# A change to a kernel

A Trainium2 kernel in raw Bass. Each change is traced through the code before it is run; then its result is given, and at the end why.

## The inputs

From the reference program:

~~~python
D_MODEL = 1024
BATCH = 1
SEQ = 256
DEPTH = 2
DEC_BATCH = 1
DEC_SEQ = 64
PAST_LEN = 256
CHUNK = 64
Q_BLOCK = 128
EPS = 1e-6
NEG_INF = -1e30
H_A = 4
DK_A = 32
DV_A = 64
GLA_RANK = 16
GLA_TAU = 16.0
H_D = 4
DK_D = 64
DV_D = 128
H_R = 4
DK_R = 64
DV_R = 64
ROPE_BASE = 10000.0
D_FF = 2816
W_GLA = H_A * DV_A
W_DIFF = H_D * DV_D
W_RET = H_R * DV_R
D_MIX = W_GLA + W_DIFF + W_RET
IN_SPLITS = (GLA_RANK, H_A * DK_A, H_A * DK_A, W_GLA, W_GLA,
             2 * H_D * DK_D, 2 * H_D * DK_D, W_DIFF,
             H_R * DK_R, H_R * DK_R, W_RET, W_RET)
D_IN = 3344
kernel_name = 'hymba_gla_diff_retention_macaron_step'
_drawn_inputs = setup_inputs
def setup_inputs(seed: int = 0) -> dict:
    key = jax.random.key(seed)
    ks = jax.random.split(key, 24)
    f32 = jnp.float32
    def nrm(k, shape, scale):
        return jax.random.normal(k, shape, f32) * scale
    def gain(k, shape):
        return 1.0 + 0.05 * jax.random.normal(k, shape, f32)
    return {
        'x_prompt': nrm(ks[0], (BATCH, SEQ, D_MODEL), 1.0),
        'x_sample': nrm(ks[1], (DEC_BATCH, DEC_SEQ, D_MODEL), 1.0),
        'cache_diff_k': nrm(ks[2], (DEPTH, DEC_BATCH, PAST_LEN, H_D, 2 * DK_D), 1.0),
        'cache_diff_v': nrm(ks[3], (DEPTH, DEC_BATCH, PAST_LEN, H_D, DV_D), 1.0),
        'state_gla': nrm(ks[4], (DEPTH, DEC_BATCH, H_A, DK_A, DV_A), 1.0),
        'state_ret': nrm(ks[5], (DEPTH, DEC_BATCH, H_R, DK_R, DV_R), 1.0),
        'ffn1_norm_pre': gain(ks[6], (DEPTH, D_MODEL)),
        'ffn1_w_up': nrm(ks[7], (DEPTH, D_MODEL, 2 * D_FF), D_MODEL ** -0.5),
        'ffn1_w_down': nrm(ks[8], (DEPTH, D_FF, D_MODEL), D_FF ** -0.5),
        'ffn1_norm_post': gain(ks[9], (DEPTH, D_MODEL)),
        'mix_norm_pre': gain(ks[10], (DEPTH, D_MODEL)),
        'w_in': nrm(ks[11], (DEPTH, D_MODEL, D_IN), D_MODEL ** -0.5),
        'w_gla_a2': nrm(ks[12], (DEPTH, GLA_RANK, H_A * DK_A), GLA_RANK ** -0.5),
        'b_gla_a': nrm(ks[13], (DEPTH, H_A * DK_A), 0.1),
        'gla_norm': gain(ks[14], (DEPTH, H_A, DV_A)),
        'diff_lambda': nrm(ks[15], (DEPTH, 4, DK_D), 0.1),
        'diff_subln': gain(ks[16], (DEPTH, DV_D)),
        'ret_norm': gain(ks[17], (DEPTH, H_R, DV_R)),
        'w_out': nrm(ks[18], (DEPTH, D_MIX, D_MODEL), D_MIX ** -0.5),
        'mix_norm_post': gain(ks[19], (DEPTH, D_MODEL)),
        'ffn2_norm_pre': gain(ks[20], (DEPTH, D_MODEL)),
        'ffn2_w_up': nrm(ks[21], (DEPTH, D_MODEL, 2 * D_FF), D_MODEL ** -0.5),
        'ffn2_w_down': nrm(ks[22], (DEPTH, D_FF, D_MODEL), D_FF ** -0.5),
        'ffn2_norm_post': gain(ks[23], (DEPTH, D_MODEL)),
    }
def setup_inputs(seed=0):
    import zlib
    import numpy as np
    out = dict(_drawn_inputs(seed))
    spreads = {}
    factors = {'diff_lambda': 3.473}
    for name, (base, spread) in spreads.items():
        noise = np.random.default_rng([zlib.crc32(name.encode()), seed]).standard_normal(out[name].shape)
        drawn = base * np.exp(spread * noise) if base else spread * noise
        out[name] = jnp.asarray(drawn.astype(out[name].dtype))
    for name, factor in factors.items():
        out[name] = (out[name] * factor).astype(out[name].dtype)
    return out
~~~

## The kernel

This version passes the check below. Parts that the changes do not touch are left out, as marked.

~~~python
from contextlib import ExitStack
import numpy as np
import concourse.bass as bass
from concourse import mybir
F32 = mybir.dt.float32
F32R = mybir.dt.float32r
U8 = mybir.dt.uint8
ACT = mybir.ActivationFunctionType
ALU = mybir.AluOpType
AX = mybir.AxisListType
P = 128
DEPTH, D, D_FF, D_IN = 2, 1024, 2816, 3344
# ... lines 13 to 17 left out
EPS = 1e-6
RANK, H, DK_A, DV_A, DK_D, DV_D, DK_R, DV_R = 16, 4, 32, 64, 64, 128, 64, 64
C_BIAS, C_GLA, C_ATT, C_RET, C_LAM, C_ATT1, C_MAPS = 0, 1, 3, 4, 6, 7, 8
PARAMS = 6 * KD + 9
ROW_B = 6 * 2 * KD
ROW_GLA, ROW_ATT, ROW_RET = ROW_B + 2, ROW_B + 6, ROW_B + 8
ROWS = ROW_B + 12
AHEAD_OUT = {3: (6,), 4: (7,), 5: (8, 9), 6: (10,)}
THIRD = ((0, 8), (8, 15), (15, 22))
N_UP, N_DOWN, N_MIX, N_OUT = 2 * KF, 3 * KD, 27, KD
U_F1, U_MIX = 0, N_UP + N_DOWN
U_OUT = U_MIX + N_MIX
U_F2 = U_OUT + N_OUT
UNITS = U_F2 + N_UP + N_DOWN
SLOTS = 6
X_IN_BANK = (4, 5, 7)
Y_BANK = (0, 1, 4, 5, 7, 2)
G_F1, G_MIX = 0, KF + KD
G_OUT = G_MIX + N_MIX
G_F2 = G_OUT + N_OUT
GROUPS = G_F2 + KF + KD
GK, GQ, GV, RQ, RK, RV, GR, RG = 0, 1, 2, 4, 6, 8, 22, 24
DQ, DKK, DV = (10, 13, 16, 19), (11, 14, 17, 20), (12, 15, 18, 21)
NZ = 22
PLACE = [sum(j not in DQ for j in range(i)) for i in range(26)]
W_IN_TILE = (1, 0, 2, 3, 18, 19, 20, 21, 22, 23, 6, 10, 14, 7, 11, 15, 8, 12, 16, 9, 13, 17, 4, 5, 24, 25)
ROW_AT = {0: (0, 0, 2), 1: (0, 2, 2), 2: (0, 4, 1), 6: (64, 0, 2), 7: (64, 2, 2), 3: (64, 4, 1)}
SQUARE_PAIRS = ((0, 6), (1, 7), (2, 3))
HEAD_ROWS = 5
HEAD_ORDER = (2, 3, 0, 1, 4, 6, 5, 7)
LATE_HI = (2, 3)
SPREAD_BANK = (3, 5, 4, 5, 4, 5, 4, 5)
STAT_OF = {"b": 4, "c": 5}
STAT_BANK = {"b": 4, "c": 6}
LEVELS = (128, 64, 32, 16, 8, 4, 2, 1, 0)
SPLITS = DKK + DV + (GV, GV + 1, RV, RV + 1)
ATT = [(h, b) for h in range(H) for b in range(3)]
# ... lines 55 to 60 stand in the diff
G_PRIOR = tuple(max([w for w in range(v) if G_BANK[w] == G_BANK[v]], default=None) for v in range(N_MIX))
def tile_steps(v, *cuts):
    at = (0,) + cuts + (KD,)
    return [("part", v, a, b) for a, b in zip(at, at[1:])]
P8 = {v: tile_steps(v, 4) for v in range(OPENING, N_MIX)}
# ... lines 66 to 77 stand in the diff
    + [("att_t", 0), ("att_s", 2), ("att_a", 1)] + P8[17][:1] + [("att_o", 0), ("ret_o", 0)] + P8[17][1:]
    + [("ret_o", 1), ("att_t", 1), ("att_s", 3), ("att_a", 2)] + P8[18][:1] + [("att_o", 1), ("ret_mu", 0)] + P8[18][1:]
    + [("ret_mu", 1), ("att_t", 2), ("att_s", 4), ("att_a", 3)] + P8[19][:1] + [("att_o", 2), ("tok", 1)] + P8[19][1:]
    + [("att_t", 3), ("tok", 5), ("att_s", 5), ("att_a", 4)] + P8[20][:1] + [("att_o", 3)] + P8[20][1:]
    + [("att_t", 4), ("att_s", 6), ("att_a", 5)] + P8[21][:1] + [("att_o", 4), ("tok", 2)] + P8[21][1:]
    + [("att_t", 5), ("squares", "g"), ("att_s", 7), ("att_a", 6)] + P8[22][:1] + [("att_o", 5), ("tok", 6)] + P8[22][1:]
    + [("att_t", 6), ("att_s", 8), ("att_a", 7)] + P8[23][:1] + [("att_o", 6), ("tok", 3), ("squares", "a")] + P8[23][1:]
    + [("att_t", 7), ("att_s", 9), ("att_a", 8), ("stat", "a"), ("root", "a")] + P8[24][:1] + [("att_o", 7)] + P8[24][1:]
    + [("att_t", 8), ("att_s", 10), ("att_a", 9), ("tok", 7)] + P8[25][:1] + [("att_o", 8), ("squares", "b")] + P8[25][1:]
    + [("att_t", 9), ("att_s", 11), ("att_a", 10)] + P8[26][:1]
    + [("att_o", 9), ("spread", 2), ("spread", 3), ("att_a", 11)] + P8[26][1:]
    + [("att_t", 10), ("hi", 2), ("hi", 3), ("stat", "b"), ("root", "b"), ("lo", 2), ("lo", 3), ("att_o", 10), ("att_t", 11), ("gates", 0), ("gates", 1),
       ("out", 0), ("spread", 0), ("spread", 1), ("att_o", 11), ("lo", 0), ("lo", 1), ("squares", "c"), ("out", 1), ("spread", 4),
       ("spread", 6), ("out", 2), ("lo", 4), ("stat", "c"), ("root", "c"), ("lo", 6), ("out", 3), ("spread", 5), ("spread", 7),
       ("out", 4), ("lo", 5), ("lo", 7), ("ahead",), ("out", 5), ("out", 6), ("out", 7)]
)
def milestones():
    pe, act, dve, pool = ["kct0", "kct1"], ["kct0", "kct1"], [], []
    for kind, *arg in SCHEDULE:
        n = arg[0] if arg else None
        if kind in ("tok", "ret_kt"):
            pe.append(f"{kind}{n}")
            act.append(f"{kind}{n}")
        elif kind == "logit":
            pe.append("logit")
            act += ["abs", "softplus"]
            dve.append("minus")
        elif kind == "decay":
            dve.append("decay")
        elif kind == "weight":
            act.append(f"weight{n}")
            pool.append(f"qk{n}")
            if n < 6:
                pool.append(f"dist{n + 2}")
# ... lines 112 to 119 stand in the diff
        elif kind == "ketok":
            pe.append("ketok")
            act.append("ketok")
        elif kind == "rot":
            dve.append(f"rot{n}")
        elif kind in ("gla_o", "ret_s", "ret_o"):
            pe.append(f"{kind}{n}")
            dve.append(f"{kind}{n}")
        elif kind == "ret_mu":
            pe.append(f"ret_mu{n}")
            dve.append(f"ret_xc{n}")
        elif kind == "ret_dec":
            dve.append("ret_dec")
        elif kind == "att_s":
            pe.append(f"att_s{n}")
            dve.append(f"att_max{n}")
            act.append(f"att_e{n}")
        elif kind == "att_a":
            dve.append(f"att_a{n}")
        elif kind == "att_t":
            pe.append(f"att_t{n}")
            act.append(f"att_t{n}")
        elif kind == "att_o":
            pe.append(f"att_o{n}")
            if n % 3 == 2:
                act.append(f"att_o{n}")
                dve.append(f"att_o{n}")
        elif kind == "squares":
            act.append(f"squares_{n}")
        elif kind == "stat":
            pe.append(f"ms_{n}")
        elif kind == "root":
            if n == "a":
                act.append("sqrt_a")
                dve.append("inv_a")
            else:
                dve.append(f"var_{n}")
# ... lines 157 to 167 left out
READER = {"tok": ("act", "tok"), "ret_kt": ("act", "ret_kt"), "ketok": ("act", "ketok"), "ret_s": ("dve", "ret_s"),
# ... lines 169 to 171 left out
def constants():
    parts, at = [], {}
    def add(name, a):
        at[name] = (sum(x.shape[1] for x in parts), a.shape[1])
# ... lines 176 to 189 left out
    lg = np.log(1.0 - 2.0 ** (-5.0 - np.arange(H)))
# ... lines 191 to 196 left out
    for h in range(H):
# ... lines 198 to 207 left out
    for j, (q, (half, c, w)) in enumerate(ROW_AT.items()):
        for h in range(w):
            rows = slice(h * P // w, (h + 1) * P // w)
# ... lines 211 to 222 left out
    return np.concatenate(parts, axis=1), at, np.concatenate(masks, axis=1).astype(np.uint8)
def build(nc, ins, outs, table_at):
    ctx = ExitStack()
    with ctx:
# ... lines 227 to 285 left out
        scores_r = nc.alloc_sbuf_tensor_at("scores_r", [P, H, 4, P], F32, offset=z0 + 4 * PLACE[DV[2]] * T)
        assert 4 * P * H <= (NZ - PLACE[DV[2]]) * T and 2 * KD <= PLACE[DKK[3]]
        rv_tok = place("rv_tok", [P, 3, 256])
        rk_tok = place("rk_tok", [P, 3, 256])
        dk_tok = place("dk_tok", [P, 3, H, P])
        dv_tok = place("dv_tok", [P, 3, H, P])
        gv_tok = place("gv_tok", [P, 3, 256])
        gk_tok = place("gk_tok", [P, 3, P])
        scores = place("scores", [P, H, 4, P])
        probs = place("probs", [P, 2, 4 * P])
        near = probs[:, :, :].rearrange("p s c -> p (s c)")[:, 0:H * 3 * 64].rearrange("p (h c) -> p h c", h=H)
        probs_t = place("probs_t", [P, 3, P])
        kc_at = here[0]
        kc_t = place("kc_t", [P, H, PAST])
        st_raw = nc.alloc_sbuf_tensor_at("st_raw", [P, 2, 512], F32, offset=kc_at)
        assert ffn_end <= kc_at and 2 * 512 <= H * PAST
        vc = place("vc", [P, 2, H * P])
# ... lines 303 to 323 left out
        kc_raw = nc.alloc_sbuf_tensor_at("kc_raw", [P, 2, H * P], F32, offset=base + 4 * (KD + KD // 2) * T)
        assert 2 * H * P <= KD // 2 * T
        ps = ctx.enter_context(nc.psum_tensor("ps", [P, 8, 512], F32))
        ps_g, ps_m = ps[:, 0:4, :], ps[:, 4:8, :]
        ps_stat, ps_rs = ps[:, 6, :], ps[:, 7, :]
        x_out = const[:, table_at["cos"][0]:table_at["cos"][0] + 3 * D].rearrange("p (i c) -> p i c", i=3)
        def half(i, hf):
            return i, slice(hf * 512, hf * 512 + 512)
# ... lines 332 to 380 left out
        def mark(who, instruction, name):
            reached[who] = reached[who] % len(MILESTONES[who]) + 1
            assert place_of[who][name] == reached[who], (who, name, MILESTONES[who][reached[who] - 1])
            instruction.then_inc(mix[who], 1)
        def after(e, l, who, name):
            e.wait_ge(mix[who], l * len(MILESTONES[who]) + place_of[who][name])
# ... lines 387 to 393 left out
        def _(sp):
# ... lines 395 to 413 left out
            for k in range(KD):
                if k % 2 == 0:
                    c = slice(k * P, (k + 2) * P)
# ... lines 417 to 436 left out
            sp.dma_start(lam_in[:, :, :, :].rearrange("p l a b -> p (l a b)"),
                         ins["diff_lambda"].rearrange("(o l) a b -> o (l a b)", o=1).broadcast_to([P, DEPTH * 4 * DK_D])
                         ).then_inc(lam_loaded, 16)
            for l in range(DEPTH):
                ffn(l, U_F1, ins["ffn1_w_up"], ins["ffn1_w_down"], 1 if l == 0 else 0)
                sp.wait_ge(w_used, l * UNITS + U_MIX + 1)
                sp.dma_start(low_rank(raw[slot(l, U_MIX)], 0), columns(ins["w_in"], l, slice(0, RANK))
                             ).then_inc(raw_in[slot(l, U_MIX)], 16)
                for v in range(1, N_MIX):
                    c = RANK + W_IN_TILE[v - 1] * P
                    load(l, U_MIX + v, slot(l, U_MIX + v), columns(ins["w_in"], l, slice(c, c + P)), KD)
# ... lines 448 to 453 left out
                for v in range(N_OUT):
                    load(l, U_OUT + v, slot(l, U_OUT + v), columns(ins["w_out"], l, slice(v * P, v * P + P)), KD)
# ... lines 456 to 471 left out
        def hi(act, l, u, i=0):
            if u >= UNITS:
                l, u = l + 1, u - UNITS
            if l < DEPTH:
                s, cols = slot(l, u), blocks_of(u) * P
                act.wait_ge(raw_in[s], 16 * i + landed(l, u))
                if u == U_MIX:
                    act.activation(low_rank(w_h[s], 0), low_rank(raw[s], 0), ACT.Copy).then_inc(w_hi, 1)
                else:
                    act.activation(w_h[s][:, 0:cols], raw[s][:, 0:cols], ACT.Copy).then_inc(w_hi, 1)
# ... lines 482 to 492 left out
        def _(pool):
# ... lines 494 to 511 left out
            def dist(l, n):
                c = LEVELS[n]
                cols = slice(0, T_P if c >= 64 else T)
                after(pool, l, "pool", f"qk{n - 2}")
                v = decay[:, cols].rearrange("p (b c) -> p b c", c=2 * c)
                mark("pool", pool.tensor_tensor(wgt[n % 2][:, cols].rearrange("p (b c) -> p b c", c=2 * c), v,
                                                v[:, :, c - 1:c].broadcast_to([P, v.shape[1], 2 * c]), ALU.subtract), f"dist{n}")
            def qk(l, n):
                cols = slice(0, T_P if LEVELS[n] >= 64 else T)
                after(pool, l, "act", f"weight{n}")
                if n >= 2:
                    after(pool, l, "pe", f"level{n - 2}")
# ... lines 524 to 530 left out
            for l in range(DEPTH):
# ... lines 532 to 535 left out
                if l == 0:
# ... lines 537 to 541 left out
                    for g in range(0, P, 32):
                        rows = slice(g, g + HEAD_ROWS)
# ... lines 544 to 559 left out
                for h in range(H):
# ... lines 561 to 569 left out
                pool.memset(near[:, :, :], 0.0)
                after(pool, l, "pe", "kct1")
                then_pass(pool)
                for b, t in ((0, 0), (1, 64), (2, 0)):
                    i = pool.memset(scores[:, :, b, t:t + 64], 0.0)
                i.then_inc(mem_set, 1)
                for kind, *arg in SCHEDULE:
                    n = arg[0] if arg else None
                    if kind == "weight":
# ... lines 579 to 581 left out
                    elif kind == "tok" and n == 7:
# ... lines 583 to 614 left out
        def _(pe):
            pe.sem_inc(w_used, SLOTS)
            def product(out, s, blk, xh, xl, first, last):
                w = slice(blk * P, blk * P + P)
# ... lines 619 to 670 left out
            def stat_x(l, m):
                pe.wait_ge(x_sum, l * 3 + m + 1)
                pe.matmul(ps_stat[:, 0:T], C("ones").broadcast_to([P, P]), ssum[:, :], start=True, stop=True).then_inc(x_stat, 1)
# ... lines 674 to 683 left out
            def gla_state_begin(l):
                pe.wait_ge(evac, l * GROUPS + G_OUT + 5)
                after(pe, l, "act", "ketok")
                pe.matmul(ps[:, 4, 0:256], gk_tok[:, 0, :], gv_tok[:, 0, :], start=True, stop=False)
            def states(l):
# ... lines 689 to 694 left out
                for j in range(2):
                    c = slice(j * P, (j + 1) * P)
# ... lines 697 to 702 left out
            def spread(l, m):
# ... lines 704 to 708 left out
                for i in range(3):
                    at = 64 if i == 2 else 0
                    mm = pe.matmul(ps_rs[:, TOK[i] + at:TOK[i] + P], inv[:, i:i + 1].broadcast_to([P, P]), C("ident")[:, at:P],
# ... lines 712 to 761 left out
            def turn_past_keys(l):
                pe.wait_ge(past_keys_in, (l + 1) * 16)
                for n in range(2):
                    for h in range(H):
                        mm = pe.transpose(ps_m[:, n, h * P:(h + 1) * P], kc_raw[:, n, h * P:(h + 1) * P], C("ident"))
# ... lines 767 to 780 left out
            def first_block(t, k):
                g, q = t % 2, t // 2
                return slice((k % 2 * 4 + g * 2 + q) * P, (k % 2 * 4 + g * 2 + q + 1) * P)
# ... lines 784 to 797 left out
            def first_opening():
# ... lines 799 to 804 left out
                pe.transpose(ps_m[:, 2, 0:2 * KD], par_in[0:2 * KD, :], C("ident")[0:2 * KD, 0:2 * KD]).then_inc(par_mm, 1)
# ... lines 806 to 816 left out
                for t in range(OPENING, OPENING + 2):
                    def part(w, v, k0, k1, first=False, last=False):
# ... lines 819 to 823 left out
                    part(w_h[t], xn_h, 0, KD, first=True)
                    part(w_h[t], xn_l, 0, KD)
                    pe.wait_ge(w_lo, t + 1)
                    part(w_l[t], xn_h, 0, KD, last=True).then_inc(w_used, 1)
                    if t == OPENING:
                        pe.wait_ge(first_consts, 16)
                        pe.wait_ge(par_loaded, N_PAR)
                        pe.transpose(ps_m[:, 3, 0:ROWS], par_in[0:ROWS, :], C("ident")[0:ROWS, 0:ROWS]).then_inc(par_mm, 1)
            half_rows = lambda h: slice(64 * (h % 2), 64 * (h % 2) + 64)
            def heads_out(bank, j, sc, v_tok, s0, q0):
                pair = (2 * j, 2 * j + 1)
                out = lambda h: ps[half_rows(h), bank, :]
                v = lambda h, i: v_tok[:, i, h * 64:(h + 1) * 64]
                s = lambda h: sc[:, h, :, :].rearrange("p b c -> p (b c)")
                for h in pair:
                    pe.matmul(out(h)[:, 0:256], v(h, 0), s(h)[:, 256:512], start=True, stop=False, skip_group_check=True)
                for h in pair:
                    pe.matmul(out(h)[:, 128:256], v(h, 1), s(h)[:, 0:128], start=False, stop=False, skip_group_check=True)
                for h in pair:
                    pe.matmul(out(h)[:, 256:320], v(h, 2), s(h)[:, 192:256], start=False, stop=False, skip_group_check=True)
                return pe.matmul(ps[:, bank, 256:320], s0[:, j, :], q0, start=False, stop=True, skip_group_check=True)
            def shared_free(l, kind, n=""):
                i = SHARED.index((kind, n))
                if i:
                    who, name = READER[SHARED[i - 1][0]]
                    after(pe, l, who, f"{name}{SHARED[i - 1][1]}")
                else:
                    pe.wait_ge(evac, l * GROUPS + G_MIX + OPENING)
            def mixer_step(l, kind, n):
                bank3 = ps[:, 3, :]
                if kind == "logit":
                    pe.wait_ge(evac, l * GROUPS + G_MIX + 1)
                    if l == 0:
                        pe.wait_ge(lam_loaded, 48)
                    mark("pe", pe.matmul(ps[:, 7, 0:T], a2[:, l, :], alr[:, :], start=True, stop=True), "logit")
                elif kind == "tok":
                    pe.wait_ge(evac, l * GROUPS + G_MIX + SPLITS[n] + 2)
                    shared_free(l, kind, n)
                    for i in range(3):
                        mm = pe.transpose(bank3[:, i * P:(i + 1) * P], z[:, PLACE[SPLITS[n]], TOK[i]:TOK[i] + P], C("ident"))
                    mark("pe", mm, f"tok{n}")
# ... lines 865 to 874 stand in the diff
                        todo = [(0, 3, 0)]
                    elif n == 1:
                        todo = [(1, 0, 0), (0, 2, 0)]
                    for tile, at, b in todo:
                        for h in range(H):
                            r = slice(h * 32, h * 32 + 32)
                            if n == 0:
                                out, k, q = ps_m[:, h, 3 * P:4 * P], slice(0, P), slice(P, 2 * P)
# ... lines 883 to 889 stand in the diff
                    after(pe, l, "dve", "k_end")
                    shared_free(l, kind)
                    for i in range(3):
                        mm = pe.transpose(bank3[:, i * P:(i + 1) * P], qk_w[0][:, 1, TOK[i]:TOK[i] + P], C("ident"))
# ... lines 894 to 904 stand in the diff
                        for hh, bank in ((0, 3), (1, 7)):
                            r = half_rows(hh)
                            mm = pe.matmul(ps[:, bank, at:at + w], k[r, si:si + P], q[r, ti:ti + w], start=st, stop=at == 128,
                                           skip_group_check=True)
                    mark("pe", mm, f"ret_s{n}")
                elif kind == "ret_kt":
                    after(pe, l, "dve", "ret_dec")
                    shared_free(l, kind, n)
                    for i in range(3):
                        mm = pe.transpose(bank3[:, i * P:(i + 1) * P], y[:, 4 + n, TOK[i]:TOK[i] + P], C("ident"))
                    mark("pe", mm, f"ret_kt{n}")
                elif kind == "ret_o":
                    after(pe, l, "dve", f"ret_s{n}")
                    shared_free(l, kind, n)
                    mark("pe", heads_out(3, n, scores_r, rv_tok, s0_r, q_r[:, n, :]), f"ret_o{n}")
                elif kind == "ret_mu":
                    after(pe, l, "dve", f"ret_o{n}")
                    shared_free(l, kind, n)
                    mark("pe", pe.matmul(bank3[:, 0:T], C("mean64"), y[:, 6 + n, :], start=True, stop=True), f"ret_mu{n}")
                elif kind == "att_s":
                    h, b = ATT[n]
                    keys = KEYS[b] * P
                    pe.wait_ge(evac, l * GROUPS + G_MIX + DKK[h] + 2)
                    after(pe, l, "dve", f"att_max{n - 1}" if n else "gla_o1")
                    k = z[:, PLACE[DKK[h]], :]
                    if b < 2:
                        for m, at in ((0, TOK[b]), (1, T + T_S + TOK[b])):
                            mm = pe.matmul(ps[:, 4 + m, 0:keys], qz[:, h % 2, at:at + P], k[:, 0:keys], start=True, stop=True)
                    else:
                        both = qz[:, h % 2, T_P:T + T_S]
                        pe.matmul(ps[:, 4, 0:PAST], both, kc_t[:, h, :], start=True, stop=True, skip_group_check=True)
                        mm = pe.matmul(ps[:, 4, PAST:keys], both, k[:, TOK[2]:T], start=True, stop=True, skip_group_check=True)
                    mark("pe", mm, f"att_s{n}")
                elif kind == "att_t":
                    after(pe, l, "dve", f"att_a{n}")
                    after(pe, l, *(("act", f"att_t{n - 1}") if n else ("dve", "gla_o1")))
                    for kt in range(KEYS[ATT[n][1]]):
# ... lines 942 to 944 left out
                elif kind == "att_o":
                    h, b = ATT[n]
                    after(pe, l, "act", f"att_t{n}")
                    if b == 0:
                        after(pe, l, "act", f"tok{4 + h}")
# ... lines 950 to 976 left out
                elif kind == "spread":
# ... lines 978 to 983 left out
                    else:
                        for i in range(3):
                            at = 64 if i == 2 else 0
                            mm = pe.matmul(ps[:, bank, TOK[i] + at:TOK[i] + P], inv_h[:, n - 4, i:i + 1].broadcast_to([P, P]),
                                           C("ident")[:, at:P], start=True, stop=True)
# ... lines 989 to 994 left out
            for l in range(DEPTH):
# ... lines 996 to 999 left out
                for kind, *arg in SCHEDULE:
                    if kind == "part":
# ... lines 1002 to 1021 left out
        def _(act):
            act.dma_start(const[:, 0:P], ins["tables"][:, 0:P]).then_inc(ident_loaded, 16)
            act.dma_start(par_in[0:DEPTH * KD, :], ins["ffn1_norm_pre"].rearrange("l (k p) -> (l k) p", p=P)).then_inc(gain_loaded, 16)
            for c in range(KD // 2):
                cols = slice(2 * c * P, 2 * (c + 1) * P)
# ... lines 1027 to 1030 left out
            def split_hi(l, n, k, src, gain):
                scale = 1.0 if gain is None else gains[l][:, gain, k:k + 1]
                dst = xw_h if gain is None else xn_h
                act.activation(dst[:, k, :], src[:, k, :], ACT.Copy, scale=scale).then_inc(xn_hi, 1)
# ... lines 1035 to 1040 left out
            def first_half_hi(k):
                s, c = k // 2, slice(k % 2 * 512, k % 2 * 512 + 512)
                act.wait_ge(raw_in[s] if k % 2 else raw_first[s], 16)
                act.activation(w_h[s][:, c], raw[s][:, c], ACT.Copy).then_inc(w_hi if k % 2 else first_hi, 1)
# ... lines 1045 to 1067 left out
            def past_keys(l):
                for n in range(2):
                    after(act, l, "pe", f"kct{n}")
                    mark("act", act.activation(kc_t[:, :, n * P:(n + 1) * P], ps_m[:, n, :].rearrange("p (h c) -> p h c", h=H),
                                               ACT.Copy), f"kct{n}")
            def state_copies(l):
                for i, name in enumerate(("gla", "ret")):
                    after(act, l, "pe", f"{name}_state")
                    copy = act.activation(st_raw[:, i, :], ps[:, 4 + i, :], ACT.Copy)
# ... lines 1077 to 1084 left out
            def y_copy(l, m, i, bank, gain):
                scale = gains[l][:, gain, m:m + 1] if i is None else gains[l][:, gain, bass.ds(m, 1)]
                act.activation(tile(y, m), ps[:, bank, 0:T], ACT.Copy, scale=scale).then_inc(evac, 1)
            def ffn(l, u0, norm, n):
# ... lines 1089 to 1091 left out
                def up_step(i, q, ahead, late):
# ... lines 1093 to 1100 left out
                    act.activation(tile(hid_h, v), up[q][:, :], ACT.Copy).then_inc(hid_hi, 1)
# ... lines 1102 to 1107 left out
                for v in range(KF - 4, KF):
# ... lines 1109 to 1114 left out
                    act.activation(hid_h[:, v, :], up[s][:, :], ACT.Copy).then_inc(hid_hi, 1)
# ... lines 1116 to 1131 left out
                y_tile(l, m + 1, None, phase, 3, 1, norm + 1, SLOTS + l * UNITS + d0 + 3 * m + 6)
                root_y(l, phase, True)
            def mixer_step(l, kind, n):
                bank3 = ps[:, 3, :]
                rows3 = bank3[:, 0:3 * P].rearrange("p (i c) -> p i c", i=3)
                if kind == "tok":
                    dst = dk_tok[:, :, n, :] if n < 4 else dv_tok[:, :, n - 4, :] if n < 8 else \
                        (gv_tok if n < 10 else rv_tok)[:, :, n % 2 * P:(n % 2 + 1) * P]
                    after(act, l, "pe", f"tok{n}")
                    mark("act", act.activation(dst, rows3, ACT.Copy), f"tok{n}")
                elif kind == "logit":
                    after(act, l, "pe", "logit")
                    mark("act", act.activation(wgt[0][:, :], ps[:, 7, 0:T], ACT.Abs, bias=smalls[l][:, C_BIAS:C_BIAS + 1]), "abs")
                    act.drain()
                    act.activation(wgt[0][:, :], wgt[0][:, :], ACT.Exp, scale=-1.0)
                    act.drain()
                    mark("act", act.activation(wgt[0][:, :], wgt[0][:, :], ACT.Ln, bias=1.0), "softplus")
                    hi(act, l, U_MIX + 8)
                    act.preload_act_table(ACT.Exp)
                elif kind == "weight":
                    c = LEVELS[n]
                    w = wgt[n % 2][:, 0:T_P if c >= 64 else T].rearrange("p (b c) -> p b c", c=2 * c)
                    if n < 2:
                        if n == 0:
                            after(act, l, "dve", "decay")
                            refs = decay[:, 0:T_P].rearrange("p (b c) -> p b c", c=64)[:, 0:3, 63]
                            act.activation(tiny[:, 20:23], refs, ACT.Copy, scale=1.0 / 16)
                            act.activation(tiny[:, 23:26], refs, ACT.Copy, scale=-1.0 / 16)
                            act.drain()
                        for b in range(T_P // (2 * c)):
                            ref = 1 if n == 0 else 2 * b
                            for side, scale in ((0, -1.0 / 16), (1, 1.0 / 16)):
                                at = slice((2 * b + side) * c, (2 * b + side + 1) * c)
                                i = act.activation(wgt[n][:, at], decay[:, at], ACT.Exp, scale=scale,
                                                   bias=tiny[:, 20 + 3 * side + ref:21 + 3 * side + ref])
                        mark("act", i, f"weight{n}")
                    else:
# ... lines 1169 to 1181 stand in the diff
                        act.activation(tiny[:, i:i + 1], decay[:, t:t + 1], ACT.Copy, scale=1.0 / 16)
                        act.activation(tiny[:, 2 + i:3 + i], decay[:, t:t + 1], ACT.Exp, scale=1.0 / 16)
                    act.drain()
                    after(act, l, "pool", "qk6")
                    act.activation(wgt[0][:, 0:T_P], decay[:, 0:T_P], ACT.Exp, scale=-1.0 / 16, bias=tiny[:, 0:1])
                    mark("act", act.activation(wgt[0][:, T_P:T], decay[:, T_P:T], ACT.Exp, scale=-1.0 / 16, bias=tiny[:, 1:2]), "to_end")
                elif kind == "ketok":
                    after(act, l, "pe", "ketok")
                    act.activation(gk_tok[:, 0:2, :], rows3[:, 0:2, :], ACT.Copy)
                    mark("act", act.activation(gk_tok[64:128, 2, :], rows3[64:128, 2, :], ACT.Copy), "ketok")
                elif kind == "ret_kt":
                    after(act, l, "pe", f"ret_kt{n}")
                    act.activation(rk_tok[:, 0:2, n * P:(n + 1) * P], rows3[:, 0:2, :], ACT.Copy)
                    mark("act", act.activation(rk_tok[64:128, 2, n * P:(n + 1) * P], rows3[64:128, 2, :], ACT.Copy), f"ret_kt{n}")
                elif kind == "att_s":
                    b, s = ATT[n][1], n % 2
                    keys = KEYS[b] * P
                    after(act, l, "dve", f"att_max{n}")
                    for m in range(2 if b < 2 else 1):
                        p = probs[:, s, m * keys:(m + 1) * keys]
                        i = act.activation(p, p, ACT.Exp, bias=tiny[:, 8 + 2 * s + m:9 + 2 * s + m],
                                           accum_out=tiny[:, 12 + 2 * s + m:13 + 2 * s + m])
                    mark("act", i, f"att_e{n}")
                elif kind == "att_t":
                    keys = KEYS[ATT[n][1]]
                    after(act, l, "pe", f"att_t{n}")
                    if n:
                        after(act, l, "pe", f"att_o{n - 1}")
                    mark("act", act.activation(probs_t[:, 0:keys, :], ps[:, 6, 0:keys * P].rearrange("p (k c) -> p k c", c=P),
                                               ACT.Copy), f"att_t{n}")
                elif kind == "att_o":
                    if n % 3 == 2:
                        after(act, l, "pe", f"att_o{n}")
                        mark("act", act.activation(y[:, 2 + n // 3, :], ps[:, 7, 0:T], ACT.Copy), f"att_o{n}")
                elif kind == "squares":
                    act.drain()
                    after(act, l, "dve", {"g": "ret_xc1", "a": "att_o5", "b": "att_o8", "c": "att_o11"}[n])
# ... lines 1219 to 1242 left out
            for l in range(DEPTH):
# ... lines 1244 to 1251 left out
                for kind, *arg in SCHEDULE:
                    if kind == "part":
# ... lines 1254 to 1270 left out
            for hf in range(2):
                r, c = half(2, hf)
                act.wait_ge(y_turn, 3 * hf + 1)
                act.activation(x_in[:, r, c], ps[:, Y_BANK[4 + hf], :], ACT.Copy, scale=inv[:, 2:3]).then_inc(y_scaled, 1)
# ... lines 1275 to 1280 left out
        def _(dve):
# ... lines 1282 to 1287 left out
            def first_half_lo(k):
                s, c = k // 2, slice(k % 2 * 512, k % 2 * 512 + 512)
                dve.wait_ge(w_hi if k % 2 else first_hi, s + 1)
                dve.tensor_tensor(w_l[s][:, c], raw[s][:, c], w_h[s][:, c], ALU.subtract).then_inc(w_lo if k % 2 else first_lo, 1)
            def other_params():
                dve.wait_ge(par_mm, 2)
                rows = ps_m[:, 3, 0:ROWS]
                dve.tensor_copy(par[:, :, 0:6 * KD].rearrange("p l (n k) -> p n l k", n=6)[:, 1:6, :, :],
                                rows[:, 2 * KD:ROW_B].rearrange("p (n l k) -> p n l k", n=5, l=DEPTH))
                for at, r, w in ((C_BIAS, ROW_B, 1), (C_GLA, ROW_GLA, 2), (C_ATT, ROW_ATT, 1), (C_RET, ROW_RET, 2)):
                    i = dve.tensor_copy(par[:, :, 6 * KD + at:6 * KD + at + w],
# ... lines 1299 to 1326 left out
            def split_lo(l, n, k, src, gain, at):
                dve.wait_ge(xn_hi, l * 32 + (8 * n + at + 1))
# ... lines 1329 to 1370 left out
            def first_begin():
                dve.wait_ge(par_mm, 1)
                dve.tensor_copy(par[:, :, 0:KD], ps_m[:, 2, 0:2 * KD].rearrange("p (l k) -> p l k", l=DEPTH)).then_inc(params, 1)
# ... lines 1374 to 1464 left out
            def new_states(l):
# ... lines 1466 to 1469 left out
                for h in range(H):
                    r, c = slice(32 * h, 32 * h + 32), slice(64 * h, 64 * h + 64)
# ... lines 1472 to 1474 left out
                for j in range(2):
                    for hh in range(2):
                        r = slice(64 * hh, 64 * hh + 64)
                        g = float((1.0 - 2.0 ** (-5.0 - (2 * j + hh))) ** T_S)
                        at = 2 * j * P + 64 * hh
                        dve.tensor_copy(st_r[r, 0, j, :], st_raw[r, 1, at:at + 64])
                        i = dve.scalar_tensor_tensor(st_r[r, 1, j, :], s0_r[r, j, 64 * hh:64 * hh + 64], g,
                                                     st_raw[r, 1, at + P:at + P + 64], ALU.mult, ALU.add)
                mark("dve", i, "states")
            def turn_blocks(n):
                i, at = (n // 4, n % 4 * 32) if n < 8 else (2, n % 4 * 32 + 64)
                for q in range(0, P, 32):
                    rows = x_out[at:at + 32, i, :].rearrange("p (k c) -> p k c", k=KD)[:, :, q:q + 32]
                    j = dve.transpose(rows, x[q:q + 32, :, 32 * n:32 * n + 32])
                if n == T // 32 - 1:
                    j.then_inc(x_turned, 1)
            def rows_out(l, m):
                dve.wait_ge(ss_sqrt, l * 3 + m + 1)
                dve.reciprocal(inv[:, 0:3], var[:, 0:3]).then_inc(inv_out, 1)
                dve.drain()
                for hf in range(2):
                    for i in range(2):
                        dve.wait_ge(y_turn, 3 * hf + 2 + i)
                        r, c = half(i, hf)
                        dve.scalar_tensor_tensor(x_out[:, r, c], ps[:, Y_BANK[2 * i + hf], :], inv[:, i:i + 1], x_out[:, r, c],
                                                 ALU.mult, ALU.add).then_inc(y_rows, 1)
            def mixer_step(l, kind, n):
                bank3 = ps[:, 3, :]
                if kind == "logit":
                    after(dve, l, "act", "abs")
                    mark("dve", dve.tensor_scalar(qk_w[0][:, 0, :], ps[:, 7, 0:T], smalls[l][:, C_BIAS:C_BIAS + 1], 0.0, ALU.add, ALU.min),
                         "minus")
                elif kind == "decay":
                    dve.drain()
                    after(dve, l, "act", "softplus")
                    dve.tensor_tensor(qk_w[0][:, 1, :], qk_w[0][:, 0, :], wgt[0][:, :], ALU.subtract)
                    dve.drain()
                    one = C("ones").broadcast_to([P, T_P])
                    la = qk_w[0][:, 1, :]
                    dve.tensor_tensor_scan(decay[:, 0:T_P], one[:, 0:T_P], la[:, 0:T_P], 0.0, ALU.mult, ALU.add)
                    mark("dve", dve.tensor_tensor_scan(decay[:, T_P:T], one[:, 0:T_S], la[:, T_P:T], 0.0, ALU.mult, ALU.add),
                         "decay")
                elif kind == "level":
# ... lines 1518 to 1543 stand in the diff
                    mark("dve", dve.tensor_tensor(q_s[:, :], q_s[:, :], z[:, GQ, T_P:T], ALU.mult), "q_start")
                    after(dve, l, "act", "to_end")
                    after(dve, l, "pe", "level6")
                    mark("dve", dve.tensor_tensor(qk_w[0][:, 1, :], z[:, GK, :], wgt[0][:, :], ALU.mult), "k_end")
                elif kind == "gla_o":
                    after(dve, l, "pe", f"gla_o{n}")
                    mark("dve", dve.tensor_copy(y[:, n, :], ps[:, 5 + n, 0:T]), f"gla_o{n}")
                elif kind == "att_s":
                    h, b = ATT[n]
                    keys, s = KEYS[b] * P, n % 2
                    maps = 2 if b < 2 else 1
                    w = maps * keys
                    pr = probs[:, s, 0:w].rearrange("p (m k) -> p m k", m=maps)
                    bias = C("bias")[:, BIAS_AT[b]:BIAS_AT[b] + keys].rearrange("p (o c) -> p o c", o=1).broadcast_to([P, maps, keys])
                    after(dve, l, "pe", f"att_s{n}")
                    if n >= 2:
                        after(dve, l, "pe", f"att_t{n - 2}")
                    dve.scalar_tensor_tensor(pr, bias, 2.0 ** (-8.0 * (h + 1) / H),
                                             ps[:, 4:4 + maps, 0:keys], ALU.mult, ALU.add)
                    dve.drain()
                    mark("dve", dve.tensor_reduce(tiny[:, 8 + 2 * s:8 + 2 * s + maps], pr, axis=AX.X, op=ALU.max, negate=True),
                         f"att_max{n}")
                elif kind == "att_a":
                    b, s = ATT[n][1], n % 2
                    keys = KEYS[b] * P
                    maps = 2 if b < 2 else 1
                    inv_p = tiny[:, 16 + 2 * s:18 + 2 * s]
                    p0 = probs[:, s, 0:keys]
                    after(dve, l, "act", f"att_e{n}")
                    dve.reciprocal(inv_p[:, 0:maps], tiny[:, 12 + 2 * s:12 + 2 * s + maps])
                    dve.drain()
                    if b < 2:
                        p1 = probs[:, s, keys:2 * keys]
                        dve.tensor_scalar(p1, p1, inv_p[:, 1:2], smalls[l][:, C_LAM:C_LAM + 1], ALU.mult, ALU.mult)
                        dve.drain()
                        i = dve.scalar_tensor_tensor(p0, p0, inv_p[:, 0:1], p1, ALU.mult, ALU.subtract)
                    else:
# ... lines 1581 to 1587 left out
                elif kind == "rot":
# ... lines 1589 to 1593 left out
                    mark("dve", dve.tensor_tensor(zt, zt, t, ALU.add), f"rot{n}")
                elif kind == "ret_dec":
# ... lines 1596 to 1600 left out
                    mark("dve", i, "ret_dec")
                elif kind == "ret_s":
                    after(dve, l, "pe", f"ret_s{n}")
# ... lines 1604 to 1606 left out
                    mark("dve", i, f"ret_s{n}")
# ... lines 1608 to 1614 left out
                elif kind == "root":
                    if n == "a":
# ... lines 1617 to 1621 left out
                        for r in (slice(32, 64), slice(96, P)):
# ... lines 1623 to 1644 left out
            for l in range(DEPTH):
# ... lines 1646 to 1678 left out
                for kind, *arg in SCHEDULE:
                    if kind == "part":
# ... lines 1681 to 1706 left out
_OUTS = {
    "y_prompt": (1, T_P, D), "y_sample": (1, T_S, D),
    "new_k_prompt": (DEPTH, 1, T_P, H, 2 * DK_D), "new_v_prompt": (DEPTH, 1, T_P, H, DV_D),
    "state_gla_prompt": (DEPTH, 1, H, DK_A, DV_A), "state_ret_prompt": (DEPTH, 1, H, DK_R, DV_R),
    "new_k_sample": (DEPTH, 1, T_S, H, 2 * DK_D), "new_v_sample": (DEPTH, 1, T_S, H, DV_D),
    "state_gla_sample": (DEPTH, 1, H, DK_A, DV_A), "state_ret_sample": (DEPTH, 1, H, DK_R, DV_R),
# ... lines 1713 to 1730 left out
~~~

## The check

Each version is built for the chip and then run in the instruction-level simulator with its race detector on. The run must end, and the outputs must be finite and agree with the reference within bounds. A version can fail by a data race, a semaphore race, a deadlock, NaN or inf, wrong values, a read of memory that it has not written, or a refusal by the build. The simulator fills memory that was never written with NaN and refuses most reads of bytes that still belong to an earlier tile.

## Change 1, to the kernel above

~~~diff
--- before.py
+++ after.py
@@ -55,6 +55,9 @@
 KEYS = (1, 2, 3)
 BIAS_AT = (0, 128, 384)
 OPENING = 4
+LEVEL_LAST = (8, 8, 3, 3, 5, 5, 7, 7, 8)
+LEVEL_FROM = {2: 8, 4: 3, 6: 5}
+LEVEL_AT = lambda n: 192 if n % 2 and n > 1 or n == 8 else 0
 WARM = (512, 512, 256)
 PIECES = 8
 G_BANK = tuple(v if v < OPENING + 2 else (v - OPENING - 2) % 3 for v in range(N_MIX))
@@ -66,12 +69,12 @@
 SCHEDULE = (
     tile_steps(4, 7)[:1] + [("logit",)] + tile_steps(4, 7)[1:] + P8[5][:1] + [("decay",)] + P8[5][1:] + tile_steps(6) + [("weight", 0)]
     + P8[7][:1] + [("weight", 1)] + P8[7][1:]
-    + [("part", 8, 0, 5), ("weight", 2), ("level", 0), ("rot", 0), ("tok", 8), ("part", 8, 5, 8), ("part", 9, 0, 3), ("weight", 3), ("level", 1), ("rot", 1),
-       ("tok", 9), ("part", 9, 3, 7), ("weight", 4), ("level", 2), ("part", 9, 7, 8), ("part", 10, 0, 4), ("weight", 5),
-       ("level", 3), ("rot", 2), ("part", 10, 4, 8), ("part", 11, 0, 1), ("weight", 6), ("level", 4), ("rot", 3), ("part", 11, 1, 6), ("tok", 10),
-       ("weight", 7), ("level", 5), ("part", 11, 6, 8), ("part", 12, 0, 3), ("gla_keys",), ("tok", 11), ("level", 6),
-       ("part", 12, 3, 8), ("level", 7), ("ketok",), ("ret_dec",), ("part", 13, 0, 5), ("level", 8), ("part", 13, 5, 8),
-       ("ret_kt", 0), ("part", 14, 0, 4), ("gla_o", 0), ("gla_o", 1), ("ret_kt", 1), ("part", 14, 4, 6), ("ret_s", 0),
+    + [("part", 8, 0, 5), ("weight", 2), ("rot", 0), ("tok", 8), ("part", 8, 5, 8), ("part", 9, 0, 3), ("weight", 3), ("level", 0), ("level", 1), ("level", 8),
+       ("rot", 1), ("tok", 9), ("part", 9, 3, 7), ("weight", 4), ("part", 9, 7, 8), ("part", 10, 0, 4), ("weight", 5),
+       ("level", 2), ("level", 3), ("rot", 2), ("part", 10, 4, 8), ("part", 11, 0, 1), ("weight", 6), ("rot", 3), ("part", 11, 1, 6),
+       ("tok", 10), ("weight", 7), ("level", 4), ("level", 5), ("part", 11, 6, 8), ("part", 12, 0, 5), ("tok", 11), ("ret_dec",),
+       ("part", 12, 5, 8), ("part", 13, 0, 2), ("level", 6), ("level", 7), ("placed",), ("gla_keys",), ("part", 13, 2, 8),
+       ("ret_kt", 0), ("part", 14, 0, 4), ("gla_o", 0), ("gla_o", 1), ("ketok",), ("part", 14, 4, 6), ("ret_kt", 1), ("ret_s", 0),
        ("part", 14, 6, 8)]
     + [("att_s", 0)] + P8[15][:1] + [("tok", 0)] + P8[15][1:]
     + [("att_s", 1), ("att_a", 0), ("ret_s", 1)] + P8[16][:1] + [("tok", 4)] + P8[16][1:]
@@ -112,8 +115,8 @@
         elif kind == "level":
             pe.append(f"level{n}")
             dve.append(f"score{n}")
-            if n == 8:
-                act.append("placed")
+        elif kind == "placed":
+            act.append("placed")
         elif kind == "gla_keys":
             act += ["from_start", "to_end"]
             dve += ["q_start", "k_end"]
@@ -865,10 +868,11 @@
                 elif kind == "level":
                     if n < 8:
                         after(pe, l, "pool", f"qk{n}")
-                    if n:
-                        after(pe, l, "dve", f"score{n - 1}")
-                    else:
+                    if n in LEVEL_FROM:
+                        after(pe, l, "dve", f"score{LEVEL_FROM[n]}")
+                    elif n == 0:
                         pe.wait_ge(evac, l * GROUPS + G_MIX + OPENING + 2)
+                    shift = LEVEL_AT(n)
                     qs, ks = (z[:, GQ, :], z[:, GK, :]) if n == 8 else (qk_w[n % 2][:, 1, :], qk_w[n % 2][:, 0, :])
                     todo = [(tile, at, b) for at, tile in ((0, 1), (1, 2), (2, 0)) for b in range(2) if n == 2 or (at, b) != (1, 0)]
                     if n == 0:
@@ -883,7 +887,7 @@
                             else:
                                 s0 = TOK[tile] + 64 * b
                                 t0 = s0 + 64 if n == 1 else s0
-                                out, k, q = ps_m[64 * b:64 * b + 64, h, 64 * at:64 * at + 64], slice(s0, s0 + 64), slice(t0, t0 + 64)
+                                out, k, q = ps_m[64 * b:64 * b + 64, h, shift + 64 * at:shift + 64 * at + 64], slice(s0, s0 + 64), slice(t0, t0 + 64)
                             mm = pe.matmul(out, ks[r, k], qs[r, q], start=True, stop=True, skip_group_check=True)
                     mark("pe", mm, f"level{n}")
                 elif kind == "ketok":
@@ -894,11 +898,12 @@
                     mark("pe", mm, "ketok")
                 elif kind == "gla_o":
                     after(pe, l, "act", "placed")
+                    after(pe, l, "dve", "q_start")
                     pe.wait_ge(states_in, (l + 1) * 96)
                     mark("pe", heads_out(5 + n, n, scores, gv_tok, s0_a, q_s[:, :]), f"gla_o{n}")
                 elif kind == "ret_s":
                     after(pe, l, "dve", "rot3")
-                    after(pe, l, "dve", f"ret_s{n - 1}" if n else "score8")
+                    after(pe, l, "dve", f"ret_s{n - 1}" if n else "score7")
                     shared_free(l, kind, n)
                     q, k = z[:, RQ + n, :], z[:, RK + n, :]
                     for at, w, si, ti, st in ((256, 256, 0, 0, True), (0, 128, P, P, False), (128, 128, TOK[2], TOK[2], False)):
@@ -1169,13 +1174,12 @@
                         after(act, l, "pool", f"dist{n}")
                         act.activation(w[:, :, 0:c], w[:, :, 0:c], ACT.Exp, scale=-1.0 / 16)
                         mark("act", act.activation(w[:, :, c:2 * c], w[:, :, c:2 * c], ACT.Exp, scale=1.0 / 16), f"weight{n}")
-                elif kind == "level":
-                    if n == 8:
-                        after(act, l, "dve", "score8")
-                        from_near = near.rearrange("p h (b c) -> p h b c", c=64)
-                        for b in (0, 2):
-                            act.activation(scores[0:64, :, b, 0:64], from_near[0:64, :, b, :], ACT.Copy)
-                        mark("act", act.activation(scores[64:P, :, 0:3, 64:P], from_near[64:P, :, :, :], ACT.Copy), "placed")
+                elif kind == "placed":
+                    after(act, l, "dve", "score7")
+                    from_near = near.rearrange("p h (b c) -> p h b c", c=64)
+                    for b in (0, 2):
+                        act.activation(scores[0:64, :, b, 0:64], from_near[0:64, :, b, :], ACT.Copy)
+                    mark("act", act.activation(scores[64:P, :, 0:3, 64:P], from_near[64:P, :, :, :], ACT.Copy), "placed")
                 elif kind == "gla_keys":
                     mark("act", act.activation(q_s[:, :], decay[:, T_P:T], ACT.Exp, scale=1.0 / 16), "from_start")
                     for i, t in enumerate((T_P - 1, T - 1)):
@@ -1518,26 +1522,27 @@
                     if n == 0:
                         dve.wait_ge(mem_set, l + 1)
                         then_pass(dve)
-                        after(dve, l, "pe", "level0")
+                        after(dve, l, "pe", "level8")
                         i = dve.tensor_copy(scores[:, :, 3, :], ps_m[:, :, 3 * P:4 * P])
                     elif n == 1:
                         dve.drain()
-                        after(dve, l, "pe", "level1")
+                        after(dve, l, "pe", "level8")
                         then_pass(dve)
                         for at in (0, 2):
                             i = dve.tensor_copy(scores[0:64, :, at, 64:P], ps_m[0:64, :, 64 * at:64 * at + 64])
                     else:
                         dve.drain()
-                        after(dve, l, "pe", f"level{n}")
+                        after(dve, l, "pe", f"level{LEVEL_LAST[n]}")
                         then_pass(dve)
                         c = LEVELS[n]
+                        new = ps_m[:, :, LEVEL_AT(n):LEVEL_AT(n) + 3 * 64]
                         if c:
                             pairs = lambda t: t.rearrange("p h (g a c) -> p h g a c", a=2, c=c)[:, :, :, 1, :]
                             m = mask[:, (n - 2) * 96:(n - 1) * 96].rearrange("p (o g c) -> p o g c", o=1, c=c)
-                            i = dve.copy_predicated(pairs(near), m.broadcast_to([P, H, 96 // c, c]), pairs(ps_m[:, :, 0:3 * 64]))
+                            i = dve.copy_predicated(pairs(near), m.broadcast_to([P, H, 96 // c, c]), pairs(new))
                         else:
                             m = mask[:, 6 * 96:8 * 96].rearrange("p (o t) -> p o t", o=1)
-                            i = dve.copy_predicated(near, m.broadcast_to([P, H, 3 * 64]), ps_m[:, :, 0:3 * 64])
+                            i = dve.copy_predicated(near, m.broadcast_to([P, H, 3 * 64]), new)
                     mark("dve", i, f"score{n}")
                 elif kind == "gla_keys":
                     after(dve, l, "act", "from_start")
~~~

### Trace

1. Hunks in order.
 - New tables `LEVEL_LAST`, `LEVEL_FROM`, `LEVEL_AT`.
 - `SCHEDULE`: levels run 0,1,8,2,...,7 in groups; `placed` becomes its own step; `gla_keys`, `ketok`, `ret_dec` and rotations move.
 - `milestones`: `placed` gets its own kind.
 - PE `level`: new waits, and output columns shifted by `LEVEL_AT(n)` in banks 4-7.
 - PE `gla_o`: extra wait on `q_start`. PE `ret_s`: waits `score7` rather than `score8`.
 - ACT: `placed` moves to its own step and waits `score7`.
 - DVE `level`: waits for the last level of its group and reads shifted columns.

2. Columns. `LEVEL_AT` parses as `192 if ((n % 2 and n > 1) or n == 8) else 0`: n=0,1,2,4,6 give 0; n=3,5,7,8 give 192. Level 0 writes columns 384:512 of banks 4-7 (`3 * P:4 * P`). Level 1 writes partitions 0:64, columns 0:64 and 128:192. Level 8 writes 192:384. The three are disjoint. Pairs (2,3), (4,5), (6,7) use 0:192 and 192:384. The group-mates do not overlap.

3. Does PE overwrite scores before DVE has read them? Level 2 waits `score8`; DVE runs score0, score1, score8 in that order, so all three reads are done. Level 4 waits `score3`, which follows score2; level 6 waits `score5`. Levels 1, 8, 3, 5, 7 have no DVE wait, but each follows its group leader on PE and writes other columns.

4. Bank collision: the PSUM page of the Trainium skill says TensorE writing and VectorE reading one bank and quadrant at once raises an error. So a read must start after the whole group has finished. `LEVEL_LAST` gives score0, score1, score8 → level8; score2,3 → level3; score4,5 → level5; score6,7 → level7. Each DVE read starts after the last PE write of its group, and the next group waits for the last read. No overlap remains.

5. What else touches banks 4-7 nearby? `logit` in bank 7 is read by `abs` and `minus`, both before `decay`, hence before qk0, which level 0 awaits. Banks 4 and 5 of tiles 4 and 5 are closed by `evac ... OPENING + 2`. Parts 6 onward use banks 0-2 and tok uses bank 3. After level 7, `gla_o` (banks 5, 6) waits `placed`, which waits `score7`. `ret_s0` (banks 3, 7) waits `score7`, now the last reader. `att_s0` waits `gla_o1`. All ordered.

6. Unwritten bytes? `todo` leaves out (at,b)=(1,0) except for n=2, so partitions 0:64, columns 256:320 of the shifted area are written by no level, yet scores 8, 3, 5, 7 read them through `copy_predicated`. Are those bytes never written? Banks 4 and 5 are filled across 512 columns by `turn_past_keys`. Bank 7 has `logit` on 0:T, T=320. Bank 6 has `ps_stat[:, 0:T]` from `stat_x`, with 128 output partitions and 320 columns; its call site is left out, but its `l * 3 + m + 1` counts three norms per layer, the mixer's among them. The stale values are finite, and `placed` does not copy rows 0:64 of block 1. The suspicion closes.

7. Order of masks. Score8 now comes before scores 2-7. Levels 2 to 7 touch only the second-half columns of each pair under a mask, while level 8 (c=0) copies raw q·k under its own mask. In the earlier order level 8 came last and was right, so its mask must not cover the decayed off-diagonal terms. The level masks are built in left-out lines; a key-in-first-half mask cannot hold the diagonal. Each score starts with `dve.drain()`, so read-modify-write of `near` stays ordered. The `mem_set` wait still stands at n=0, ahead of score8's first write to `near`.

8. Deadlock. Pool `qk{n}` waits `level{n-2}`.
 - qk2 needs level0, which needs only qk0 and evac; level1 needs qk1; level8 needs no qk.
 - dist4 follows qk2, dist5 follows qk3, so weights 4 and 5 proceed on ACT.
 - qk4 on Pool waits level2, which needs qk2 and score8; neither needs qk4. qk5 needs level3. dist6 and dist7 follow, and weights 6, 7 come after levels 2, 3 in the schedule.
 - qk6 waits level4 (qk4, score3); qk7 waits level5 (qk5). Level 6 needs qk6 and score5; level 7 needs qk7.
 - Scores wait on level numbers earlier in the same schedule group. PE runs 0,1,8 without waiting on their scores. No cycle appears.

9. Milestone counting. `mark` asserts the position in lists built from `SCHEDULE`, and each engine walks that schedule. ACT marks `placed`, then `from_start`, `to_end`; the lists append them in that order. `after` uses positions by name, so level8 preceding level2 is counted rightly.

10. Moved `gla_keys` and `ketok`. `to_end` writes `wgt[0]` after qk6; `k_end` writes `qk_w[0][:, 1, :]` after level6, its last reader. `ketok` waits `k_end`. Previously `ketok` preceded `gla_o` and ordered `q_start` for it; the new `after(pe, l, "dve", "q_start")` replaces that. `gla_state_begin` still awaits `ketok`. `ret_dec` follows rot3 on DVE with drained scores 4 and 5 between. `ret_kt` awaits `ret_dec`.

11. Bank 3 sharing. `shared_free` takes the previous user from `SHARED`, whose definition is left out, so the verdict cannot rest on it. The new order ret_kt0, ketok, ret_kt1, ret_s0 gives each a reader in `READER`.

12. Weighing: no fault was found. The riskiest new access is the DVE read of a shifted half while PE may write the same bank, closed by `after(dve, l, "pe", f"level{LEVEL_LAST[n]}")` with `LEVEL_FROM`. The left-out `SHARED`, rotation and mask lines keep some doubt. A pass is expected.

Verdict before the run: it passes the check (chance of passing: 86 in 100).

### Result

The version passed the check. It also gave the right result on a Trainium2 chip.

## Why change 1 passed

A near version failed with a data race:

~~~text
RaceCondition: Single-core race (core 0)
READ(q_s_91) without proper synchronization with prior op WRITE(q_s_91) which is Activation instruction #225, but this READ is only synchronized with Activation instructions through #224.
Prior Instruction I-7517 : ACT Activation out=[dt.float32@q_s_91_set:[[64, 128], [1, 64]]] in=[dt.float32@decay_85_set+256:[[320, 128], [1, 64]], 0, 0.0625, 0] func=ActivationFunctionType.Exp  update:S[mix_act]++1
[cut]
~~~

From that version to this one:

~~~diff
--- before.py
+++ after.py
@@ -899,4 +899,5 @@
                 elif kind == "gla_o":
                     after(pe, l, "act", "placed")
+                    after(pe, l, "dve", "q_start")
                     pe.wait_ge(states_in, (l + 1) * 96)
                     mark("pe", heads_out(5 + n, n, scores, gv_tok, s0_a, q_s[:, :]), f"gla_o{n}")
~~~

The change moves `("gla_keys",)` so that it follows `("placed",)`. `placed` now waits only `score7`, and ACT marks it before it issues the `Exp` into `q_s`, marked `from_start`. Before the change, `gla_keys` stood ahead of levels 6 to 8, so ACT issued that `Exp` before `placed`, and PE's wait on `placed` also covered it. After the move, `after(pe, l, "act", "placed")` stops one ACT increment short.

The message shows exactly this: the READ of `q_s` is synchronized "only ... through #224", while the `Exp` with scale 0.0625 and `S[mix_act]++1` is #225. The cut message does not name the reading instruction; the reader is likely `heads_out(..., s0_a, q_s[:, :])` in `gla_o`, since the one line added there removes the fault.

`after(pe, l, "dve", "q_start")` closes it: DVE's in-place multiply into `q_s` carries that mark, and DVE's `gla_keys` step begins with `after(dve, l, "act", "from_start")`. So the read follows both the ACT write and the DVE write. The deciding rule, from the code and the message, is that a wait on an engine's mark does not cover what that engine issues after the mark. That this version is free of the race is shown by its simulator pass; the chip run separately gave the right result.

The trace in hindsight. The forecast was right; step 10 decided it by finding the `q_start` wait, though step 12 ranked a PSUM read as riskiest.

Step 10 is true in "Previously `ketok` preceded `gla_o` and ordered `q_start` for it": PE's `ketok` waits `k_end`, which follows `q_start` on DVE. For the ACT write the old `placed` wait sufficed as well, since `gla_keys` preceded `level 8`.

Step 7 is false in "Each score starts with `dve.drain()`": score0 has none, though it does not write `near`.

Step 8 is false in "Scores wait on level numbers earlier in the same schedule group": score0 and score1 wait `level8`, and scores 2, 4 and 6 wait levels 3, 5 and 7, which all stand later in the group. There is still no cycle, because PE issues each group without waiting on that group's scores.

Steps 6, 7 and 11 leaned on left-out lines: the `stat_x` call, the masks, `SHARED`. The pass settles these for the simulator, and the correct chip output supports the mask order.

To carry over. When a schedule change moves a producer past the mark its reader waits on, recheck that the awaited mark still follows every write to the buffer, here `q_s` against `placed`.
